# A change to a kernel

A Trainium2 kernel in raw Bass. Each change is traced through the code before it is run; then its result is given, and at the end why.

## The inputs

From the reference program:

~~~python
D_MODEL = 1024
BATCH = 1
SEQ = 512
DEPTH = 2
DEC_BATCH = 8
DEC_SEQ = 8
PAST_LEN = 4096
PAGE_SIZE = 128
CONV_WIDTH = 512
CONV_K = 3
RET_HEADS = 4
RET_DK = 128
RET_DV = 256
RET_QK_WIDTH = RET_HEADS * RET_DK
RET_V_WIDTH = RET_HEADS * RET_DV
RET_CHUNK = 128
MEM_LEN = 256
MEM_HEADS = 4
MEM_HEAD_DIM = 128
MEM_WIDTH = MEM_HEADS * MEM_HEAD_DIM
N_BRANCH = 3
D_FF = 4 * D_MODEL
ROPE_BASE = 10000.0
LN_EPS = 1e-5
GN_EPS = 1e-6
DEEPNORM_ALPHA = (2 * DEPTH) ** 0.25
DEEPNORM_BETA = (8 * DEPTH) ** -0.25
SPLITS = (CONV_WIDTH, CONV_WIDTH, CONV_WIDTH, RET_QK_WIDTH, RET_QK_WIDTH,
          RET_V_WIDTH, RET_V_WIDTH, MEM_WIDTH, N_BRANCH * D_MODEL)
IN_WIDTH = sum(SPLITS)
kernel_name = "hybrid_conv_retention_memory_deepnorm_step"
_drawn_inputs = setup_inputs
def setup_inputs(seed: int = 0) -> dict:
    key = jax.random.key(seed)
    ks = jax.random.split(key, 24)
    f32 = jnp.float32
    nrm = lambda k, shape, scale: jax.random.normal(k, shape, f32) * scale
    return {
        "x_prompt": nrm(ks[0], (BATCH, SEQ, D_MODEL), 1.0),
        "x_sample": nrm(ks[1], (DEC_BATCH, DEC_SEQ, D_MODEL), 1.0),
        "cache_mem_k": nrm(ks[2], (DEPTH, DEC_BATCH, MEM_LEN, MEM_HEADS, MEM_HEAD_DIM), 1.0),
        "cache_mem_v": nrm(ks[3], (DEPTH, DEC_BATCH, MEM_LEN, MEM_HEADS, MEM_HEAD_DIM), 1.0),
        "state_conv": nrm(ks[4], (DEPTH, DEC_BATCH, CONV_K - 1, CONV_WIDTH), 1.0),
        "state_ret": nrm(ks[5], (DEPTH, DEC_BATCH, RET_HEADS, RET_DK, RET_DV), RET_DK ** -0.5),
        "mem_prompt": nrm(ks[6], (BATCH, MEM_LEN, D_MODEL), 1.0),
        "w_in": nrm(ks[7], (DEPTH, D_MODEL, IN_WIDTH), D_MODEL ** -0.5),
        "b_gate": nrm(ks[8], (DEPTH, N_BRANCH * D_MODEL), 0.02),
        "conv_w": nrm(ks[9], (DEPTH, CONV_K, CONV_WIDTH), CONV_K ** -0.5),
        "ret_gn_g": 1.0 + nrm(ks[10], (DEPTH, RET_V_WIDTH), 0.02),
        "w_conv_out": nrm(ks[11], (DEPTH, CONV_WIDTH, D_MODEL), CONV_WIDTH ** -0.5),
        "w_ret_out": nrm(ks[12], (DEPTH, RET_V_WIDTH, D_MODEL), RET_V_WIDTH ** -0.5),
        "w_mem_out": nrm(ks[13], (DEPTH, MEM_WIDTH, D_MODEL), MEM_WIDTH ** -0.5),
        "w_out": nrm(ks[14], (DEPTH, D_MODEL, D_MODEL), DEEPNORM_BETA * D_MODEL ** -0.5),
        "w_mem_kv": nrm(ks[15], (DEPTH, D_MODEL, 2 * MEM_WIDTH), D_MODEL ** -0.5),
        "ln1_g": 1.0 + nrm(ks[16], (DEPTH, D_MODEL), 0.02),
        "ln1_b": nrm(ks[17], (DEPTH, D_MODEL), 0.02),
        "w_up": nrm(ks[18], (DEPTH, D_MODEL, D_FF), D_MODEL ** -0.5),
        "w_down": nrm(ks[19], (DEPTH, D_FF, D_MODEL), DEEPNORM_BETA * D_FF ** -0.5),
        "ln2_g": 1.0 + nrm(ks[20], (DEPTH, D_MODEL), 0.02),
        "ln2_b": nrm(ks[21], (DEPTH, D_MODEL), 0.02),
    }
def setup_inputs(seed=0):
    import zlib
    import numpy as np
    out = dict(_drawn_inputs(seed))
    spreads = {}
    factors = {'b_gate': 8.0, 'ret_gn_g': 8.0}
    for name, (base, spread) in spreads.items():
        noise = np.random.default_rng([zlib.crc32(name.encode()), seed]).standard_normal(out[name].shape)
        drawn = base * np.exp(spread * noise) if base else spread * noise
        out[name] = __import__('jax').numpy.asarray(drawn.astype(out[name].dtype))
    for name, factor in factors.items():
        out[name] = (out[name] * factor).astype(out[name].dtype)
    return out
~~~

## The kernel

This version passes the check below. Parts that the changes do not touch are left out, as marked.

~~~python
import numpy as np
import concourse.bass as bass
from concourse import mybir
F32 = mybir.dt.float32
F32R = mybir.dt.float32r
ALU = mybir.AluOpType
ACT = mybir.ActivationFunctionType
AX = mybir.AxisListType
DEPTH = 2
D = 1024
SEQ, NB, TS = 512, 8, 8
NS = NB * TS
N = NS + SEQ
HALF = N // 2
P = 128
KT = D // P
CW, H, DK, DV, ML = 512, 4, 128, 256, 256
CHUNK = 128
NCH = SEQ // CHUNK
ALPHA = (2 * DEPTH) ** 0.25
LN_EPS, GN_EPS = 1e-5, 1e-6
ATT_SCALE = P ** -0.5
RET_SCALE = DK ** -0.5
LOG_G = [float(np.log1p(-np.exp2(-5.0 - h))) for h in range(H)]
G_CHUNK = [float(np.exp(CHUNK * g)) for g in LOG_G]
G_TS = [float(np.exp(TS * g)) for g in LOG_G]
PAD = NB * (TS + 2) + SEQ + 2
C_CB, C_CC, C_CH, C_RQ, C_MQ, C_GATE = 0, 512, 1024, 1536, 4608, 5120
T_RQK, T_RV, T_RG, T_RO, T_KV, T_MQ, T_CC, T_CH, T_CB = 0, 8, 16, 24, 40, 48, 52, 56, 60
T_AM, T_WO, T_FF, TILES = 64, 96, 104, 168
STATE_RING = 5
KV_RING = 5
SHIFT_TILES = 3
RING = 4
PIECE = KT * P
K_COS = 0
K_SIN = K_COS + N
K_DMP = K_SIN + N
K_DMS = K_DMP + H * P
K_QDP = K_DMS + H * NS
K_QDS = K_QDP + H * P
K_KDP = K_QDS + H * NS
K_KDS = K_KDP + H
K_ID = K_KDS + H * NB
K_MEAN = K_ID + P
K_ALL = K_MEAN + P
V_BG, V_GN, V_CONV, V_LG1, V_LB1, V_LG2, V_LB2 = 0, 24, 32, 44, 52, 60, 68
V_ALL = 76
SIDE = [[], [], [], []]
# ... lines 50 to 70 left out
def use(l, bank, tag):
    return l * len(SIDE[bank]) + SIDE[bank].index(tag) + 1
def layers(nc, xT, memT, kT_cache, v_cache, conv_state, ret_state, w_in, w_conv_out, w_ret_out,
# ... lines 74 to 76 left out
    def place(name, shape, dt, offset=None):
        size = 4 * int(np.prod(shape[1:]))
        if offset is None:
            offset, at[0] = at[0], at[0] + (size + 31) // 32 * 32
        return nc.alloc_sbuf_tensor_at(name, shape, dt, offset=offset)
    def here():
        return at[0]
# ... lines 84 to 86 left out
    x_hi = place("x_hi", [P, KT, N], F32R)
    x_lo = place("x_lo", [P, KT, N], F32R)
# ... lines 89 to 101 left out
    S = place("S", [P, H, DV], F32, a_r + 8192)
# ... lines 103 to 111 left out
    def c_at(name, shape, dt, first):
        return place(name, shape, dt, a_c + 4 * first)
# ... lines 114 to 137 left out
    shift = c_at("shift", [P, N], F32, 9728)
    racc, dacc, sqacc, var, inv = (place(n, [P, N], F32, a_g + 4 * N * i)
                                   for i, n in enumerate(("racc", "dacc", "sqacc", "var", "inv")))
    sq = place("sq", [P, 2, N], F32, a_g + 20 * N)
# ... lines 142 to 158 left out
    per_d = table_sb[:, K_MEAN:K_MEAN + P]
    def const3(first, a, b, p=P):
        return table_sb[0:p, first:first + a * b].rearrange("p (a b) -> p a b", a=a)
    def vcol(i):
        return vec[:, i:i + 1]
    def s_in(b):
        b %= STATE_RING
        return s_in_c[:, b, :, :] if b < 2 else s_in_g[:, :, :] if b == 2 else s_in_v[:, b - 3, :, :]
    def kv_slot(i):
        i %= KV_RING
        return kv_c[:, i, :] if i < 2 else kv_z[:, i - 2, :] if i < 4 else kv_g[:, :]
    gp = nc.alloc_psum_tensor("gp", [P, 4, 512], F32)
    qb = nc.alloc_psum_tensor("qb", [P, 4, 512], F32)
    def pair(par):
        return gp[:, 2 * par:2 * par + 2, 0:HALF]
    def halves(ap):
        return ap.rearrange("p (a b) -> p a b", a=2)
    sem = nc.alloc_semaphore
    split_done = sem("split_done")
    tile_done = sem("tile_done")
    pair_free = [sem(f"pair_free{i}") for i in range(2)]
    stage_full = [sem(f"stage_full{i}") for i in range(RING)]
    hi_done = sem("hi_done")
    split_begun = sem("split_begun")
    side_full = [sem(f"side_full{i}") for i in range(4)]
    side_free = [sem(f"side_free{i}") for i in range(4)]
    dve_step = sem("dve_step")
    act_step = sem("act_step")
    table_in, x_in, vec_in, hist_in, mem_in = (sem(n) for n in ("table_in", "x_in", "vec_in", "hist_in", "mem_in"))
    s_in_full = [sem(f"s_in_full{i}") for i in range(STATE_RING)]
    s_out_done = [sem(f"s_out_done{i}") for i in range(STATE_RING)]
    values_done = sem("values_done")
    oT_ready = sem("oT_ready")
    kv_full = [sem(f"kv_full{i}") for i in range(KV_RING)]
    kv_used = sem("kv_used")
# ... lines 194 to 213 left out
    sum_ready = sem("sum_ready")
    shift_in = sem("shift_in")
    d_ready = sem("d_ready")
    sq_ready = sem("sq_ready")
    sq_added = sem("sq_added")
# ... lines 219 to 222 left out
    y1_ready = sem("y1_ready")
    xh_in = sem("xh_in")
    r_ready = sem("r_ready")
    relu_in = sem("relu_in")
    hid_ready = sem("hid_ready")
    km_out, st_out, tail_out, y_out = sem("km_out"), sem("st_out"), sem("tail_out"), sem("y_out")
    def filled(eng, l, bank, tag):
        eng.wait_ge(side_full[bank], use(l, bank, tag))
    def drained(eng, l, bank, tag):
        eng.wait_ge(side_free[bank], use(l, bank, tag) + 1)
    def tile_is_done(eng, l, t):
        eng.wait_ge(tile_done, l * TILES + t + 1 + RING)
# ... lines 235 to 237 left out
    def _(sp):
        def load(l, t, slot, src):
            sp.wait_ge(split_done, l * TILES + t + 1)
            rows = src.shape[0] * src.shape[1] // P
            sp.dma_start(stage[:, slot, 0:rows * P].rearrange("p (k c) -> p k c", k=rows),
                         src.rearrange("l (k p) c -> p (l k) c", p=P)).then_inc(stage_full[slot], 16)
        def four(l, t, w, col, rows=slice(0, D)):
            for i in range(4):
                load(l, t + i, i, w[bass.ds(l, 1), rows, bass.ds(col + i * P, P)])
        with sp.Fori(0, DEPTH) as l:
            with sp.Fori(0, 6) as j:
                four(l, j * 4 + T_RQK, w_in, j * 512 + C_RQ)
            with sp.Fori(0, 2) as j:
                four(l, j * 8 + T_RO, w_in, j * 512 + C_GATE + D)
                four(l, j * 8 + T_RO + 4, w_ret_out, j * 512)
            with sp.Fori(0, 2) as j:
                four(l, j * 4 + T_KV, w_mem_kv, j * 512)
            four(l, T_MQ, w_in, C_MQ)
            four(l, T_CC, w_in, C_CC)
            with sp.Fori(0, 2) as j:
                four(l, j * 4 + T_CH, w_in, j * (C_CB - C_CH) + C_CH)
            for br, w in ((0, w_conv_out), (1, w_mem_out)):
                with sp.Fori(0, 2) as j:
                    four(l, j * 8 + T_AM + 16 * br, w_in, j * 512 + C_GATE + 2 * D * br)
                    four(l, j * 8 + T_AM + 16 * br + 4, w, j * 512, slice(0, CW))
            with sp.Fori(0, 2) as j:
                four(l, j * 4 + T_WO, w_out, j * 512)
            with sp.Fori(0, 4) as g:
                with sp.Fori(0, 2) as j:
                    four(l, g * 16 + j * 4 + T_FF, w_up, g * D + j * 512)
                with sp.Fori(0, 2) as j:
                    four(l, g * 16 + j * 4 + T_FF + 8, w_down, j * 512, bass.ds(g * D, D))
        sp.wait_ge(r_ready, DEPTH * 16)
        sp.dma_start(yT.rearrange("(k p) n -> p k n", p=P), r[:, :, :]).then_inc(y_out, 16)
        sp.wait_ge(y_out, 16)
        sp.wait_ge(km_out, 32 * DEPTH)
        sp.wait_ge(st_out, 16 * DEPTH)
        sp.wait_ge(tail_out, 16 * DEPTH)
        for i in range(STATE_RING):
            sp.wait_ge(s_out_done[i], 16 * state_loads(i) * DEPTH)
    @block.gpsimd
    def _(pool):
        pool.sem_inc(split_done, RING)
        def split_four(l, first):
            n = l * TILES + first
            for s in range(RING):
                pool.wait_ge(tile_done, n + s + 1)
                pool.wait_ge(stage_full[s], l * (TILES * 4) + first * 4 + 16)
                pool.sem_inc(split_begun, 1)
                nc.gpsimd.tensor_scalar(w_hi[:, s, :], stage[:, s, :], 1.0, 1.0, ALU.mult, ALU.mult).then_inc(hi_done, 1)
                pool.wait_ge(hi_done, n + s + 1)
                nc.gpsimd.tensor_tensor(w_lo[:, s, :], stage[:, s, :], w_hi[:, s, :].bitcast(F32),
                                        ALU.subtract).then_inc(split_done, 1)
        def centre(l, x):
            pool.wait_ge(rest_in, l * 4 + 2 * x + 1)
            for k in range(2, KT):
                nc.gpsimd.tensor_tensor(r[:, k, :], r[:, k, :], racc[:, :], ALU.subtract).then_inc(centred_p, 1)
        with pool.Fori(0, DEPTH) as l:
            with pool.Fori(0, T_FF // RING) as it:
                split_four(l, it * RING)
            centre(l, 0)
            with pool.Fori(0, (TILES - T_FF) // RING) as it:
                split_four(l, it * RING + T_FF)
            centre(l, 1)
    @block.tensor
    def _(pe):
        mm = nc.tensor.matmul
        pe.sem_inc(tile_done, RING)
        def product(l, t, half_t, i, hi, lo, nk=KT, wait_k=None):
            pe.wait_ge(split_done, l * TILES + t + 1 + RING)
            pe.wait_ge(pair_free[i % 2], l * (TILES // 2) + half_t + 1)
            n, last = 0, None
            for k in range(nk):
                if wait_k is not None:
                    wait_k(k)
                for w, x in ((w_hi, hi), (w_hi, lo), (w_lo, hi)):
                    for half in range(2):
                        last = mm(gp[:, 2 * (i % 2) + half, 0:HALF], w[:, i % 4, k * P:(k + 1) * P],
                                  x(k, half), start=(n == 0), stop=(n == 3 * nk - 1))
                    n += 1
            last.then_inc(tile_done, 1)
        def tiles_of(buf, first=None):
            def get(k, half):
                if first is None:
                    return buf[:, k, half * HALF:(half + 1) * HALF]
                return buf[:, bass.ds(first + k, 1), half * HALF:(half + 1) * HALF].rearrange("p a b -> p (a b)")
            return get
        X = (tiles_of(x_hi), tiles_of(x_lo))
        B = (tiles_of(b_hi), tiles_of(b_lo))
        M = (tiles_of(m_hi), tiles_of(m_lo))
        def take(l, bank, tag):
            pe.wait_ge(side_free[bank], use(l, bank, tag))
        def f32(out, lhsT, rhs, start=True, stop=True, shared=False):
            return mm(out, lhsT, rhs, start=start, stop=stop, **({"skip_group_check": True} if shared else {}))
        def transpose(out, in_, p=P):
            return nc.tensor.transpose(out, in_, ident[0:p, 0:p])
        def flip(out, in_, p=P):
            return f32(out, in_, ident[0:p, 0:p])
        pe.wait_ge(table_in, 16)
        with pe.Fori(0, DEPTH) as l:
            for i in range(8):
                product(l, T_RQK + i, (T_RQK + i) // 2, i, *X,
                        wait_k=(lambda k: pe.wait_ge(x_ready, l * 16 + k + 1)) if i == 0 else None)
            with pe.Fori(0, 2) as j:
                for i in (0, 2):
# ... lines 343 to 355 left out
                                n += 1
                        if t == 4:
                            last.then_inc(values_done, 1)
                    last.then_inc(tile_done, 2)
            def swish(i):
                product(l, T_RG + i, (T_RG + i) // 2, i, *X)
            pe.wait_ge(rot_done, l * 8 + 8 + 2)
            pe.wait_ge(v_ready, l * 8 + 8)
            for c in range(NCH):
                cols = slice(NS + c * P, NS + (c + 1) * P)
                take(l, 0, ("sc", c))
                for h in range(H):
                    last = f32(qb[:, 0, h * P:(h + 1) * P], kT[:, h, cols], qT[:, h, cols])
                last.then_inc(side_full[0], 1)
                take(l, 1, ("kt", c))
                for h in range(H):
                    last = transpose(qb[:, 1, h * P:(h + 1) * P], kT[:, h, cols])
                last.then_inc(side_full[1], 1)
                swish(2 * c)
                drained(pe, l, 0, ("sc", c))
                for bank in (2, 3):
                    take(l, bank, ("o", c))
                    for h in (2 * bank - 4, 2 * bank - 3):
                        out = qb[:, bank, (h % 2) * DV:(h % 2 + 1) * DV]
                        last = f32(out, sc[:, h, :], v[:, c + 1, h * DV:(h + 1) * DV], stop=(c == 0))
                        if c > 0:
                            last = f32(out, qd[:, h, :], S[:, h, :], start=False)
                    last.then_inc(side_full[bank], 1)
                drained(pe, l, 1, ("kt", c))
                for bank in (0, 1):
# ... lines 386 to 397 left out
            def sample_out(h):
                return qb[0:NS, 2 + h // 2, (h % 2) * DV:(h % 2 + 1) * DV]
            def ret_gate(i):
                product(l, T_RO + i, (T_RO + i) // 2, i, *X)
# ... lines 402 to 476 left out
            Z = (tiles_of(b_hi, 0), tiles_of(b_lo, 0))
            Y = (tiles_of(b_hi, 4), tiles_of(b_lo, 4))
            def conv(*tiles):
                for n in tiles:
                    product(l, T_AM + n, (T_AM + n) // 2, n, *(Z if n // 4 % 2 else X), nk=4 if n // 4 % 2 else KT)
            pe.wait_ge(mq_ready, l * 4 + 4)
            pe.wait_ge(km_ready, l * 8 + 8)
            def qk(h):
                b0 = 2 * (h % 2)
                for bank in (0, 1):
                    take(l, b0 + bank, ("qk", h))
                    for t in (2 * bank, 2 * bank + 1):
                        last = f32(qb[:, b0 + bank, (t % 2) * ML:(t % 2 + 1) * ML],
                                   mq[:, h, NS + t * P:NS + (t + 1) * P], km[:, h, :])
                    last.then_inc(side_full[b0 + bank], 1)
            def pt(h):
                b0 = 2 * (h % 2)
                pe.wait_ge(p_ready, l * 5 + h + 1)
                for m in (0, 1):
                    take(l, b0 + m, ("pt", h))
                    for t in range(4):
                        last = transpose(qb[:, b0 + m, t * P:(t + 1) * P], pr[:, h % 2, t, m * P:(m + 1) * P])
                    last.then_inc(side_full[b0 + m], 1)
            def pv(h):
                b0 = 2 * (h % 2)
                drained(pe, l, b0, ("pt", h))
                drained(pe, l, b0 + 1, ("pt", h))
                for m in (0, 1):
                    last = f32(qb[:, b0, :], vm[:, m, h * P:(h + 1) * P], pT[:, m, :], start=(m == 0), stop=(m == 1))
                last.then_inc(side_full[b0], 1)
# ... lines 507 to 545 left out
            for n in range(2 * H):
                m, h = n // H, n % H
                last = flip(qb[:, 0, n * NS:(n + 1) * NS], pr_s[0:NS, h, m * P:(m + 1) * P], NS)
            last.then_inc(side_full[0], 1)
            conv(12)
            drained(pe, l, 0, ("pt", "s"))
            take(l, 1, ("pv", "s"))
            for b in range(NB):
# ... lines 554 to 557 left out
                for h in range(H):
                    for m in range(2):
                        last = f32(qb[:, 1, h * NS + b * TS:h * NS + (b + 1) * TS],
                                   kv_slot(i)[:, m * CW + h * P:m * CW + (h + 1) * P],
                                   pT_s[:, m, h, b * TS:(b + 1) * TS], start=(m == 0), stop=(m == 1))
                last.then_inc(side_full[1] if b == NB - 1 else kv_used, 1)
            conv(14, 15)
            with pe.Fori(0, 2) as j:
                for i in range(4):
                    product(l, j * 8 + T_AM + 16 + i, j * 4 + (T_AM + 16 + i) // 2, i, *X)
                drained(pe, l, 1, ("pv", "s"))
                for i in range(4):
                    product(l, j * 8 + T_AM + 20 + i, j * 4 + (T_AM + 20 + i) // 2, i, *Y, nk=4)
            def average(tag, banks, *parts):
                for n, (wait, rows) in enumerate(parts):
                    wait()
                    for half, bank in enumerate(banks):
                        if n == 0:
                            take(l, bank, tag)
                        last = f32(qb[:, bank, 0:HALF], per_d, rows[:, half * HALF:(half + 1) * HALF],
                                   start=(n == 0), stop=(n == len(parts) - 1))
                        if n == len(parts) - 1:
                            last.then_inc(side_full[bank], 1)
            def norm_shift(x):
                average(("shift", x), (0, 1), (lambda: pe.wait_ge(sum_ready, l * 4 + 2 * x + 1), racc))
            def norm_stats(x):
                average(("mean", x), (0, 1), (lambda: pe.wait_ge(sum_ready, l * 4 + 2 * x + 2), dacc),
                        (lambda: pe.wait_ge(d_ready, l * 16 + 8 * x + 8), r[:, KT - 1, :]))
                average(("sq", x), (2, 3), (lambda: pe.wait_ge(sq_added, l * 12 + 6 * x + 6), sqacc),
                        (lambda: pe.wait_ge(sq_ready, l * 16 + 8 * x + 8), sq[:, (KT - 1) % 2, :]))
            for i in range(8):
                if i == SHIFT_TILES + 1:
                    norm_shift(0)
                product(l, T_WO + i, (T_WO + i) // 2, i, *M,
                        wait_k=(lambda k: pe.wait_ge(m_ready, l * 8 + k + 1)) if i == 0 else None)
            norm_stats(0)
            def mlp(g, last):
                for i in range(8):
                    product(l, g * 16 + T_FF + i, g * 8 + (T_FF + i) // 2, i, *X,
                            wait_k=(lambda k: pe.wait_ge(x_ready, l * 16 + 8 + k + 1)) if i == 0 else None)
                for i in range(8):
                    if last and i == SHIFT_TILES + 1:
                        norm_shift(1)
                    product(l, g * 16 + T_FF + 8 + i, g * 8 + (T_FF + 8 + i) // 2, i, *B,
                            wait_k=(lambda k: pe.wait_ge(hid_ready, l * 32 + g * 8 + k + 1 + 2)) if i == 0 else None)
            with pe.Fori(0, 3) as g:
                mlp(g, False)
            mlp(3, True)
            norm_stats(1)
    @block.scalar
    def _(act):
        act_fn = nc.scalar.activation
        act.dma_start(table_sb[:, :], table).then_inc(table_in, 16)
        act.dma_start(r[:, :, :], xT.rearrange("(k p) n -> p k n", p=P)).then_inc(x_in, 16)
        def free_pair(ins, i):
            ins.then_inc(pair_free[i % 2], 1)
        def gate_tile(l, t, i, br, tile):
            tile_is_done(act, l, t)
            ins = act_fn(halves(gate[:, i, :]), pair(i % 2), ACT.Sigmoid, bias=vcol(V_BG + br * KT + tile))
            free_pair(ins, i)
        act.wait_ge(table_in, 16)
        with act.Fori(0, DEPTH) as l:
            act.wait_ge(x_ready, l * 16 + 8)
            act.dma_start(vec[:, :], vectors[bass.ds(l, 1), :, :].rearrange("l p c -> (l p) c")).then_inc(vec_in, 16)
            act.dma_start(hist[:, :, :, :].rearrange("p a b c -> p (a b c)"),
                          conv_state[bass.ds(l, 1), :, :].rearrange("l p c -> (l p) c")).then_inc(hist_in, 16)
            for i in range(8):
                tile_is_done(act, l, T_RQK + i)
# ... lines 626 to 632 left out
            def state_in(b):
                act.dma_start(s_in(b), ret_state[bass.ds(l, 1), b, :, :, :].rearrange("l h d e -> d (l h) e")
                              ).then_inc(s_in_full[b % STATE_RING], 16)
            for b in range(3):
                state_in(b)
            for i in range(4):
                cols = slice(i * 2 * P, (i + 1) * 2 * P)
                act.wait_ge(values_done, l * 4 + i + 1)
                act_fn(v[:, 1:5, cols], gp[:, 0:2, :].rearrange("p a (b c) -> p (a b) c", b=2), ACT.Copy).then_inc(v_ready, 1)
                act.wait_ge(v_ready, l * 8 + 2 * i + 1)
                act.sem_inc(pair_free[0], 1)
# ... lines 644 to 647 left out
            def sigmoid(i):
                tile_is_done(act, l, T_RG + i)
                if i >= 2:
                    act.wait_ge(pair_free[i % 2], l * (TILES // 2) + (T_RG + i - 2) // 2 + 2)
                act_fn(halves(tmp[:, i % 2, :]), pair(i % 2), ACT.Sigmoid).then_inc(sig_in, 1)
            def root(c, p):
                act.wait_ge(var_in, l * 5 + c + 1)
                act_fn(sd[0:p, :], ve[0:p, :], ACT.Sqrt).then_inc(std_in, 1)
# ... lines 656 to 718 left out
            def cache_in(i):
                src = (kT_cache[bass.ds(l, 1), i, :, :].rearrange("l p c -> (l p) c") if i < NB else
                       v_cache[bass.ds(l, 1), i - NB, :, :].rearrange("l (m p) c -> p (l m) c", p=P))
                dst = kv_slot(i) if i < NB else kv_slot(i).rearrange("p (m c) -> p m c", m=2)
                act.dma_start(dst, src).then_inc(kv_full[i % KV_RING], 16)
            def cache_next(i):
                old = i - KV_RING
                if old == NB - 1:
                    filled(act, l, 3, ("qk", "s"))
                else:
                    act.wait_ge(kv_used, l * 14 + old + 1 - (old >= NB))
                cache_in(i)
            for i in range(KV_RING):
                cache_in(i)
            def conv_gate(n):
                gate_tile(l, T_AM + n, n % 4, 0, n // 8 * 4 + n % 4)
            def exps(n, banks, width, p, out):
                act.wait_ge(nb_ready, l * 5 + n + 1)
                for t in range(4):
                    ins = act_fn(out[0:p, t, :], qb[0:p, banks[t // 2], (t % 2) * ML:(t % 2 + 1) * ML], ACT.Exp,
                                 bias=nb[0:p, n % 2, t:t + 1], scale=ATT_SCALE, accum_out=rs[0:p, n % 2, t:t + 1])
                    if t % 2:
                        ins.then_inc(side_free[banks[t // 2]], 1)
            def head_exps(h):
                b0 = 2 * (h % 2)
                exps(h, (b0, b0 + 1), ML, P, pr[:, h % 2, :, :])
            def transposed(h):
                b0 = 2 * (h % 2)
                for m in range(2):
                    filled(act, l, b0 + m, ("pt", h))
                    if m == 0 and h > 0:
                        filled(act, l, 2 - b0, ("pv", h - 1))
                    act_fn(pT[:, m, :], qb[:, b0 + m, :], ACT.Copy).then_inc(side_free[b0 + m], 1)
# ... lines 752 to 784 left out
            def norm(x):
                for bank in (0, 1):
                    filled(act, l, bank, ("shift", x))
                act_fn(halves(shift[:, :]), qb[:, 0:2, 0:HALF], ACT.Copy, scale=KT / SHIFT_TILES).then_inc(shift_in, 1)
                act.wait_ge(shift_in, l * 2 + x + 1)
                for bank in (0, 1):
                    act.sem_inc(side_free[bank], 1)
                for k in range(KT):
                    act.wait_ge(d_ready, l * 16 + 8 * x + k + 1)
                    if k >= 2:
                        act.wait_ge(sq_added, l * 12 + 6 * x + max(1, k - 2))
                    act_fn(sq[:, k % 2, :], r[:, k, :], ACT.Square).then_inc(sq_ready, 1)
                    if k == KT - 2:
                        act_fn(warm[:, :], per_d[:, 0:1], ACT.Sqrt)
                for bank in (0, 1):
                    filled(act, l, bank, ("mean", x))
                act.wait_ge(sum_ready, l * 4 + 2 * x + 2)
                act_fn(halves(racc[:, :]), qb[:, 0:2, 0:HALF], ACT.Copy).then_inc(rest_in, 1)
                act_fn(halves(shift[:, :]), qb[:, 0:2, 0:HALF], ACT.Square).then_inc(rest_in, 1)
                act.wait_ge(lvar_in, l * 2 + x + 1)
                act_fn(var[:, :], var[:, :], ACT.Sqrt).then_inc(lstd_in, 1)
                b = (V_LB1, V_LB2)[x]
                for k in range(KT):
                    act.wait_ge(y1_ready, l * 16 + 8 * x + k + 1)
                    act_fn(x_hi[:, k, :], r[:, k, :], ACT.Identity, bias=vcol(b + k)).then_inc(xh_in, 1)
                for k in range(KT):
                    act.wait_ge(x_ready, l * 16 + 8 * x + 8 + k + 1)
                    ins = act_fn(r[:, k, :], r[:, k, :], ACT.Identity, bias=vcol(b + k))
                    if x == 0:
                        ins.then_inc(act_step, 1)
                        act.wait_ge(act_step, k + 1)
                        ins = act_fn(r[:, k, :], r[:, k, :], ACT.Copy, scale=ALPHA)
                    ins.then_inc(r_ready, 1)
            act.sem_clear(act_step)
            norm(0)
            with act.Fori(0, 4) as g:
                for i in range(8):
                    tile_is_done(act, l, g * 16 + T_FF + i)
                    act.wait_ge(hid_ready, l * 32 + g * 8 + i + 1)
                    act_fn(halves(relu[:, i % 2, :]), pair(i % 2), ACT.Relu).then_inc(relu_in, 1)
                    act.wait_ge(relu_in, l * 32 + g * 8 + i + 1)
                    act.sem_inc(pair_free[i % 2], 1)
            norm(1)
            act.wait_ge(r_ready, l * 16 + 16)
    @block.vector
    def _(dve):
        vec_ = nc.vector
        steps = [0]
        def link(ins):
            steps[0] += 1
            ins.then_inc(dve_step, 1)
            dve.wait_ge(dve_step, steps[0])
        def split(hi, lo, x):
            link(vec_.tensor_copy(hi, x))
            return vec_.tensor_tensor(lo, x, hi.bitcast(F32), ALU.subtract)
        for i in range(2):
            dve.sem_inc(pair_free[i], 1)
        for i in range(4):
            dve.sem_inc(side_free[i], 1)
        dve.sem_inc(rot_done, 2)
        dve.sem_inc(hid_ready, 2)
        dve.wait_ge(x_in, 16)
        for k in range(KT):
            split(x_hi[:, k, :], x_lo[:, k, :], r[:, k, :]).then_inc(x_ready, 1)
        dve.wait_ge(table_in, 16)
        dve.wait_ge(x_ready, 8)
        with dve.Fori(0, DEPTH) as l:
            dve.sem_clear(dve_step)
            steps[0] = 0
            for i in range(8):
# ... lines 855 to 857 left out
                link(vec_.tensor_tensor(rot[:, i % 2, 1, :], rot[:, i % 2, 1, :], table_sb[:, K_SIN:K_SIN + N], ALU.mult))
                vec_.tensor_tensor(dst, rot[:, i % 2, 0, :], rot[:, i % 2, 1, :], ALU.add).then_inc(rot_done, 1)
            def swish(i):
                dve.wait_ge(sig_in, l * 8 + i + 1)
                vec_.scalar_tensor_tensor(halves(sil[:, i, :]), pair(i % 2), vcol(V_GN + i), halves(tmp[:, i % 2, :]),
                                          ALU.mult, ALU.mult).then_inc(pair_free[i % 2], 1)
            dve.wait_ge(vec_in, l * 16 + 16)
            def group_norm(c, p, between=lambda: None):
                for h in range(H):
                    if h % 2 == 0:
# ... lines 868 to 895 left out
                def state():
                    for bank in (0, 1):
                        filled(dve, l, bank, ("kv", c))
                        for h in (2 * bank, 2 * bank + 1):
                            ins = vec_.scalar_tensor_tensor(S[:, h, :], S[:, h, :], G_CHUNK[h],
                                                            qb[:, bank, (h % 2) * DV:(h % 2 + 1) * DV], ALU.mult, ALU.add)
                        ins.then_inc(side_free[bank], 1)
# ... lines 903 to 905 left out
            def gated(k):
                if k == 0:
                    dve.wait_ge(oT_ready, l * 8 + 8)
                    dve.wait_ge(pair_free[1], l * (TILES // 2) + (T_RG + 7) // 2 + 2)
                t = tmp[:, k % 2, 0:SEQ]
                link(vec_.tensor_tensor(t, oT[:, k, NS:N], sil[:, k, NS:N], ALU.mult))
                split(b_hi[:, k, NS:N], b_lo[:, k, NS:N], t).then_inc(b_ready, 1)
# ... lines 913 to 996 left out
            def maxima(n, view, p):
                link(vec_.reduce_max(mx[0:p, n % 2, :], view, axis=AX.X))
                vec_.tensor_scalar(nb[0:p, n % 2, :], mx[0:p, n % 2, :], -ATT_SCALE, None, ALU.mult).then_inc(nb_ready, 1)
            def scores(b0, p):
                return qb[0:p, b0:b0 + 2, :].rearrange("p a (b c) -> p (a b) c", b=2)
            def normalise(n, buf, p):
                link(vec_.reciprocal(ri[0:p, n % 2, :], rs[0:p, n % 2, :]))
                for t in range(4):
                    ins = vec_.tensor_scalar(buf[0:p, t, :], buf[0:p, t, :], ri[0:p, n % 2, t:t + 1], None, ALU.mult)
                ins.then_inc(p_ready, 1)
            def head_max(h):
                for bank in (0, 1):
                    filled(dve, l, 2 * (h % 2) + bank, ("qk", h))
                maxima(h, scores(2 * (h % 2), P), P)
            def head_norm(h):
                for bank in (0, 1):
                    drained(dve, l, 2 * (h % 2) + bank, ("qk", h))
                normalise(h, pr[:, h % 2, :, :], P)
            def head_out(h):
                b0 = 2 * (h % 2)
                filled(dve, l, b0, ("pv", h))
                link(vec_.tensor_copy(b_hi[:, 4 + h, NS:N], qb[:, b0, :]))
                vec_.tensor_tensor(b_lo[:, 4 + h, NS:N], qb[:, b0, :], b_hi[:, 4 + h, NS:N].bitcast(F32),
                                   ALU.subtract).then_inc(side_free[b0], 1)
            def branch_out(br, n):
                t, m, i = T_AM + 16 * br + 4 + n // 4 * 8 + n % 4, n, n % 4
                tile_is_done(dve, l, t)
                vec_.tensor_tensor(halves(tmp[:, i % 2, :]), pair(i % 2), halves(gate[:, i, :]),
                                   ALU.mult).then_inc(pair_free[i % 2], 1)
                dve.wait_ge(pair_free[i % 2], l * (TILES // 2) + t // 2 + 2)
                link(vec_.tensor_tensor(r[:, m, :], r[:, m, :], tmp[:, i % 2, :], ALU.add))
                if br == 1:
                    split(m_hi[:, m, :], m_lo[:, m, :], r[:, m, :]).then_inc(m_ready, 1)
# ... lines 1030 to 1062 left out
            link(vec_.tensor_copy(b_hi[:, 4:8, 0:NS], o4))
            vec_.tensor_tensor(b_lo[:, 4:8, 0:NS], o4, b_hi[:, 4:8, 0:NS].bitcast(F32), ALU.subtract).then_inc(side_free[1], 1)
            branch_out(0, 6)
            branch_out(0, 7)
            for n in range(KT):
                branch_out(1, n)
            dve.wait_ge(m_ready, l * 8 + 8)
            def statistics(x, m, link):
                d0, s0, q0 = l * 16 + 8 * x, l * 4 + 2 * x, l * 12 + 6 * x
                def centre(k):
                    vec_.tensor_tensor(r[:, k, :], r[:, k, :], shift[:, :], ALU.subtract).then_inc(d_ready, 1)
                def add(k):
                    dve.wait_ge(d_ready, d0 + k + 1)
                    ins = vec_.tensor_tensor(dacc[:, :], dacc[:, :], r[:, k, :], ALU.add)
                    if k == KT - 2:
                        ins.then_inc(sum_ready, 1)
                    else:
                        link(ins)
                def add_square(k):
                    dve.wait_ge(sq_ready, d0 + k + 1)
                    if k > 1:
                        dve.wait_ge(sq_added, q0 + k - 1)
                    vec_.tensor_tensor(sqacc[:, :], sq[:, 0, :] if k == 1 else sqacc[:, :], sq[:, k % 2, :],
                                       ALU.add).then_inc(sq_added, 1)
                if m == 1:
                    link(vec_.tensor_tensor(racc[:, :], r[:, 0, :], r[:, 1, :], ALU.add))
                elif m == 2:
                    vec_.tensor_tensor(racc[:, :], racc[:, :], r[:, 2, :], ALU.add).then_inc(sum_ready, 1)
                elif m == 3:
                    dve.wait_ge(shift_in, l * 2 + x + 1)
                    dve.wait_ge(sum_ready, s0 + 1)
                    for k in range(SHIFT_TILES):
                        centre(k)
                    link(vec_.scalar_tensor_tensor(dacc[:, :], shift[:, :], -float(SHIFT_TILES), racc[:, :],
                                                   ALU.mult, ALU.add))
                elif m == 4:
                    centre(3)
                    centre(4)
                    add(3)
                    add(4)
                    add_square(1)
                elif m == 5:
                    centre(5)
                    add_square(2)
                    add(5)
                    add_square(3)
                    add_square(4)
                elif m == 6:
                    centre(6)
                    add_square(5)
                    add(6)
                    add_square(6)
                elif m == 7:
                    centre(7)
            for m in range(KT):
                t = T_WO + m
                tile_is_done(dve, l, t)
                vec_.scalar_tensor_tensor(halves(r[:, m, :]), halves(x_hi[:, m, :].bitcast(F32)), ALPHA, pair(m % 2),
                                          ALU.mult, ALU.add).then_inc(pair_free[m % 2], 1)
                dve.wait_ge(pair_free[m % 2], l * (TILES // 2) + t // 2 + 2)
                link(vec_.scalar_tensor_tensor(r[:, m, :], x_lo[:, m, :].bitcast(F32), ALPHA, r[:, m, :], ALU.mult, ALU.add))
                statistics(0, m, link)
            def norm(x):
                def centre(k):
                    vec_.tensor_tensor(r[:, k, :], r[:, k, :], racc[:, :], ALU.subtract).then_inc(centred, 1)
                dve.wait_ge(rest_in, l * 4 + 2 * x + 1)
                dve.wait_ge(sq_ready, l * 16 + 8 * x + 8)
                centre(0)
                for bank in (2, 3):
                    filled(dve, l, bank, ("sq", x))
                dve.wait_ge(rest_in, l * 4 + 2 * x + 2)
                vec_.scalar_tensor_tensor(halves(var[:, :]), qb[:, 2:4, 0:HALF], LN_EPS, halves(shift[:, :]),
                                          ALU.add, ALU.subtract).then_inc(lvar_in, 1)
                dve.wait_ge(lvar_in, l * 2 + x + 1)
                for bank in range(4):
                    dve.sem_inc(side_free[bank], 1)
                centre(1)
                dve.wait_ge(lstd_in, l * 2 + x + 1)
                link(vec_.reciprocal(inv[:, :], var[:, :]))
                g, b = ((V_LG1, V_LB1), (V_LG2, V_LB2))[x]
                def low(k):
                    dve.wait_ge(xh_in, l * 16 + 8 * x + k + 1)
                    vec_.scalar_tensor_tensor(x_lo[:, k, :], r[:, k, :], vcol(b + k), x_hi[:, k, :].bitcast(F32),
                                              ALU.add, ALU.subtract).then_inc(x_ready, 1)
                for k in range(KT):
                    if k < 2:
                        dve.wait_ge(centred, l * 4 + 2 * x + k + 1)
                    else:
                        dve.wait_ge(centred_p, l * 12 + 6 * x + k - 1)
                    vec_.scalar_tensor_tensor(r[:, k, :], r[:, k, :], vcol(g + k), inv[:, :], ALU.mult,
                                              ALU.mult).then_inc(y1_ready, 1)
                    if k:
                        low(k - 1)
                low(KT - 1)
            norm(0)
            base = steps[0]
            def group(g, first_step, last):
                n = [0]
                def glink(ins):
                    n[0] += 1
                    ins.then_inc(dve_step, 1)
                    dve.wait_ge(dve_step, first_step + n[0])
                for i in range(8):
                    dve.wait_ge(relu_in, l * 32 + g * 8 + i + 1)
                    t = relu[:, i % 2, :]
                    glink(vec_.tensor_tensor(t, t, t, ALU.mult))
                    glink(vec_.tensor_copy(b_hi[:, i, :], t))
                    vec_.tensor_tensor(b_lo[:, i, :], t, b_hi[:, i, :].bitcast(F32), ALU.subtract).then_inc(hid_ready, 1)
                dve.wait_ge(r_ready, l * 16 + 8)
                for m in range(KT):
                    tile_is_done(dve, l, g * 16 + T_FF + 8 + m)
                    vec_.tensor_tensor(halves(r[:, m, :]), halves(r[:, m, :]), pair(m % 2), ALU.add).then_inc(pair_free[m % 2], 1)
                    if last:
                        dve.wait_ge(pair_free[m % 2], l * (TILES // 2) + g * 8 + (T_FF + 8 + m) // 2 + 2)
                        statistics(1, m, glink)
                return n[0]
            with dve.Fori(0, 3) as g:
# ... lines 1180 to 1186 left out
def state_loads(slot):
    return len(range(slot, NB, STATE_RING))
def kv_loads(slot):
    return len(range(slot, 2 * NB, KV_RING))
def shape_table():
    t = np.zeros((P, K_ALL), np.float32)
    pos = np.concatenate([np.tile(4096 + np.arange(TS), NB), np.arange(SEQ)]).astype(np.float32)
# ... lines 1194 to 1213 left out
def kernel(**inputs):
# ... lines 1215 to 1218 left out
    def columns(x):
        return x.reshape(DEPTH, -1, P).transpose(0, 2, 1)
# ... lines 1221 to 1237 left out
    args = [nc.dram_tensor(f"in_{n}", x.shape, F32, kind="ExternalInput").ap() for n, x in ins.items()]
    args += [nc.dram_tensor(f"out_{n}", s, F32, kind="ExternalOutput").ap() for n, s in outs.items()]
# ... lines 1240 to 1250 left out
~~~

## The check

Each version is built for the chip and then run in the instruction-level simulator with its race detector on. The run must end, and the outputs must be finite and agree with the reference within bounds. A version can fail by a data race, a semaphore race, a deadlock, NaN or inf, wrong values, a read of memory that it has not written, or a refusal by the build. The simulator fills memory that was never written with NaN and refuses most reads of bytes that still belong to an earlier tile.

## Change 1, to the kernel above

~~~diff
--- before.py
+++ after.py
@@ -184,7 +184,8 @@
     side_free = [sem(f"side_free{i}") for i in range(4)]
     dve_step = sem("dve_step")
     act_step = sem("act_step")
-    table_in, x_in, vec_in, hist_in, mem_in = (sem(n) for n in ("table_in", "x_in", "vec_in", "hist_in", "mem_in"))
+    table_in, vec_in, hist_in, mem_in = (sem(n) for n in ("table_in", "vec_in", "hist_in", "mem_in"))
+    x_in = [sem(f"x_in{k}") for k in range(KT)]
     s_in_full = [sem(f"s_in_full{i}") for i in range(STATE_RING)]
     s_out_done = [sem(f"s_out_done{i}") for i in range(STATE_RING)]
     values_done = sem("values_done")
@@ -267,9 +268,10 @@
                     four(l, g * 16 + j * 4 + T_FF, w_up, g * D + j * 512)
                 with sp.Fori(0, 2) as j:
                     four(l, g * 16 + j * 4 + T_FF + 8, w_down, j * 512, bass.ds(g * D, D))
-        sp.wait_ge(r_ready, DEPTH * 16)
-        sp.dma_start(yT.rearrange("(k p) n -> p k n", p=P), r[:, :, :]).then_inc(y_out, 16)
-        sp.wait_ge(y_out, 16)
+        for k in range(KT):
+            sp.wait_ge(r_ready, DEPTH * 16 - KT + k + 1)
+            sp.dma_start(yT[k * P:(k + 1) * P, :], r[:, k, :]).then_inc(y_out, 16)
+        sp.wait_ge(y_out, 16 * KT)
         sp.wait_ge(km_out, 32 * DEPTH)
         sp.wait_ge(st_out, 16 * DEPTH)
         sp.wait_ge(tail_out, 16 * DEPTH)
@@ -333,7 +335,6 @@
             return nc.tensor.transpose(out, in_, ident[0:p, 0:p])
         def flip(out, in_, p=P):
             return f32(out, in_, ident[0:p, 0:p])
-        pe.wait_ge(table_in, 16)
         with pe.Fori(0, DEPTH) as l:
             for i in range(8):
                 product(l, T_RQK + i, (T_RQK + i) // 2, i, *X,
@@ -359,6 +360,7 @@
                     last.then_inc(tile_done, 2)
             def swish(i):
                 product(l, T_RG + i, (T_RG + i) // 2, i, *X)
+            pe.wait_ge(table_in, 16)
             pe.wait_ge(rot_done, l * 8 + 8 + 2)
             pe.wait_ge(v_ready, l * 8 + 8)
             for c in range(NCH):
@@ -568,23 +570,29 @@
                 drained(pe, l, 1, ("pv", "s"))
                 for i in range(4):
                     product(l, j * 8 + T_AM + 20 + i, j * 4 + (T_AM + 20 + i) // 2, i, *Y, nk=4)
-            def average(tag, banks, *parts):
-                for n, (wait, rows) in enumerate(parts):
-                    wait()
-                    for half, bank in enumerate(banks):
-                        if n == 0:
-                            take(l, bank, tag)
-                        last = f32(qb[:, bank, 0:HALF], per_d, rows[:, half * HALF:(half + 1) * HALF],
-                                   start=(n == 0), stop=(n == len(parts) - 1))
-                        if n == len(parts) - 1:
-                            last.then_inc(side_full[bank], 1)
+            def average(banks, rows, start=True, stop=True):
+                for half, bank in enumerate(banks):
+                    last = f32(qb[:, bank, 0:HALF], per_d, rows[:, half * HALF:(half + 1) * HALF], start=start, stop=stop)
+                    if stop:
+                        last.then_inc(side_full[bank], 1)
             def norm_shift(x):
-                average(("shift", x), (0, 1), (lambda: pe.wait_ge(sum_ready, l * 4 + 2 * x + 1), racc))
+                pe.wait_ge(sum_ready, l * 4 + 2 * x + 1)
+                for bank in (0, 1):
+                    take(l, bank, ("shift", x))
+                average((0, 1), racc)
             def norm_stats(x):
-                average(("mean", x), (0, 1), (lambda: pe.wait_ge(sum_ready, l * 4 + 2 * x + 2), dacc),
-                        (lambda: pe.wait_ge(d_ready, l * 16 + 8 * x + 8), r[:, KT - 1, :]))
-                average(("sq", x), (2, 3), (lambda: pe.wait_ge(sq_added, l * 12 + 6 * x + 6), sqacc),
-                        (lambda: pe.wait_ge(sq_ready, l * 16 + 8 * x + 8), sq[:, (KT - 1) % 2, :]))
+                pe.wait_ge(sum_ready, l * 4 + 2 * x + 2)
+                for bank in (0, 1):
+                    take(l, bank, ("mean", x))
+                average((0, 1), dacc, stop=False)
+                pe.wait_ge(sq_added, l * 12 + 6 * x + 6)
+                for bank in (2, 3):
+                    take(l, bank, ("sq", x))
+                average((2, 3), sqacc, stop=False)
+                pe.wait_ge(d_ready, l * 16 + 8 * x + 8)
+                average((0, 1), r[:, KT - 1, :], start=False)
+                pe.wait_ge(sq_ready, l * 16 + 8 * x + 8)
+                average((2, 3), sq[:, (KT - 1) % 2, :], start=False)
             for i in range(8):
                 if i == SHIFT_TILES + 1:
                     norm_shift(0)
@@ -607,15 +615,15 @@
     @block.scalar
     def _(act):
         act_fn = nc.scalar.activation
+        for k in range(KT):
+            act.dma_start(r[:, k, :], xT[k * P:(k + 1) * P, :]).then_inc(x_in[k], 16)
         act.dma_start(table_sb[:, :], table).then_inc(table_in, 16)
-        act.dma_start(r[:, :, :], xT.rearrange("(k p) n -> p k n", p=P)).then_inc(x_in, 16)
         def free_pair(ins, i):
             ins.then_inc(pair_free[i % 2], 1)
         def gate_tile(l, t, i, br, tile):
             tile_is_done(act, l, t)
             ins = act_fn(halves(gate[:, i, :]), pair(i % 2), ACT.Sigmoid, bias=vcol(V_BG + br * KT + tile))
             free_pair(ins, i)
-        act.wait_ge(table_in, 16)
         with act.Fori(0, DEPTH) as l:
             act.wait_ge(x_ready, l * 16 + 8)
             act.dma_start(vec[:, :], vectors[bass.ds(l, 1), :, :].rearrange("l p c -> (l p) c")).then_inc(vec_in, 16)
@@ -804,10 +812,7 @@
                 act.wait_ge(lvar_in, l * 2 + x + 1)
                 act_fn(var[:, :], var[:, :], ACT.Sqrt).then_inc(lstd_in, 1)
                 b = (V_LB1, V_LB2)[x]
-                for k in range(KT):
-                    act.wait_ge(y1_ready, l * 16 + 8 * x + k + 1)
-                    act_fn(x_hi[:, k, :], r[:, k, :], ACT.Identity, bias=vcol(b + k)).then_inc(xh_in, 1)
-                for k in range(KT):
+                def residual(k):
                     act.wait_ge(x_ready, l * 16 + 8 * x + 8 + k + 1)
                     ins = act_fn(r[:, k, :], r[:, k, :], ACT.Identity, bias=vcol(b + k))
                     if x == 0:
@@ -815,6 +820,13 @@
                         act.wait_ge(act_step, k + 1)
                         ins = act_fn(r[:, k, :], r[:, k, :], ACT.Copy, scale=ALPHA)
                     ins.then_inc(r_ready, 1)
+                for k in range(KT):
+                    act.wait_ge(y1_ready, l * 16 + 8 * x + k + 1)
+                    act_fn(x_hi[:, k, :], r[:, k, :], ACT.Identity, bias=vcol(b + k)).then_inc(xh_in, 1)
+                    if x == 1 and k >= 2:
+                        residual(k - 2)
+                for k in range(KT - 2 if x == 1 else 0, KT):
+                    residual(k)
             act.sem_clear(act_step)
             norm(0)
             with act.Fori(0, 4) as g:
@@ -843,8 +855,8 @@
             dve.sem_inc(side_free[i], 1)
         dve.sem_inc(rot_done, 2)
         dve.sem_inc(hid_ready, 2)
-        dve.wait_ge(x_in, 16)
         for k in range(KT):
+            dve.wait_ge(x_in[k], 16)
             split(x_hi[:, k, :], x_lo[:, k, :], r[:, k, :]).then_inc(x_ready, 1)
         dve.wait_ge(table_in, 16)
         dve.wait_ge(x_ready, 8)
@@ -1071,6 +1083,9 @@
                 d0, s0, q0 = l * 16 + 8 * x, l * 4 + 2 * x, l * 12 + 6 * x
                 def centre(k):
                     vec_.tensor_tensor(r[:, k, :], r[:, k, :], shift[:, :], ALU.subtract).then_inc(d_ready, 1)
+                def shifted(k):
+                    dve.wait_ge(d_ready, d0 + k)
+                    dve.sem_inc(d_ready, 1)
                 def add(k):
                     dve.wait_ge(d_ready, d0 + k + 1)
                     ins = vec_.tensor_tensor(dacc[:, :], dacc[:, :], r[:, k, :], ALU.add)
@@ -1091,36 +1106,39 @@
                 elif m == 3:
                     dve.wait_ge(shift_in, l * 2 + x + 1)
                     dve.wait_ge(sum_ready, s0 + 1)
-                    for k in range(SHIFT_TILES):
+                    for k in range(SHIFT_TILES + 1):
                         centre(k)
                     link(vec_.scalar_tensor_tensor(dacc[:, :], shift[:, :], -float(SHIFT_TILES), racc[:, :],
                                                    ALU.mult, ALU.add))
                 elif m == 4:
-                    centre(3)
-                    centre(4)
+                    shifted(4)
                     add(3)
                     add(4)
                     add_square(1)
                 elif m == 5:
-                    centre(5)
+                    shifted(5)
                     add_square(2)
                     add(5)
                     add_square(3)
                     add_square(4)
                 elif m == 6:
-                    centre(6)
+                    shifted(6)
                     add_square(5)
                     add(6)
                     add_square(6)
                 elif m == 7:
-                    centre(7)
+                    shifted(7)
+            def less_shift(m, link):
+                if m > SHIFT_TILES:
+                    link(vec_.tensor_tensor(r[:, m, :], r[:, m, :], shift[:, :], ALU.subtract))
             for m in range(KT):
                 t = T_WO + m
+                link(vec_.tensor_scalar(r[:, m, :], x_hi[:, m, :].bitcast(F32), ALPHA, None, ALU.mult))
+                link(vec_.scalar_tensor_tensor(r[:, m, :], x_lo[:, m, :].bitcast(F32), ALPHA, r[:, m, :], ALU.mult, ALU.add))
+                less_shift(m, link)
                 tile_is_done(dve, l, t)
-                vec_.scalar_tensor_tensor(halves(r[:, m, :]), halves(x_hi[:, m, :].bitcast(F32)), ALPHA, pair(m % 2),
-                                          ALU.mult, ALU.add).then_inc(pair_free[m % 2], 1)
+                vec_.tensor_tensor(halves(r[:, m, :]), halves(r[:, m, :]), pair(m % 2), ALU.add).then_inc(pair_free[m % 2], 1)
                 dve.wait_ge(pair_free[m % 2], l * (TILES // 2) + t // 2 + 2)
-                link(vec_.scalar_tensor_tensor(r[:, m, :], x_lo[:, m, :].bitcast(F32), ALPHA, r[:, m, :], ALU.mult, ALU.add))
                 statistics(0, m, link)
             def norm(x):
                 def centre(k):
@@ -1170,6 +1188,8 @@
                     vec_.tensor_tensor(b_lo[:, i, :], t, b_hi[:, i, :].bitcast(F32), ALU.subtract).then_inc(hid_ready, 1)
                 dve.wait_ge(r_ready, l * 16 + 8)
                 for m in range(KT):
+                    if last:
+                        less_shift(m, glink)
                     tile_is_done(dve, l, g * 16 + T_FF + 8 + m)
                     vec_.tensor_tensor(halves(r[:, m, :]), halves(r[:, m, :]), pair(m % 2), ALU.add).then_inc(pair_free[m % 2], 1)
                     if last:
~~~

### Trace

1. The diff, in order.
 - Semaphores: `x_in` becomes `KT`=8 semaphores.
 - SP: y leaves in 8 DMAs of `r[:, k, :]`, `y_out` totals 128.
 - PE: `wait_ge(table_in, 16)` moves from before the loop to after the value tiles.
 - PE: `average` and `norm_stats` are rewritten. Banks 0,1 and 2,3 are opened first and closed later.
 - ACT: x arrives in 8 DMAs, the table follows, and the `table_in` wait is gone.
 - ACT: for `x == 1` `residual(k - 2)` is interleaved with the `x_hi` writes.
 - DVE: per-tile `x_in[k]` waits, `shifted`, `less_shift`, `centre` over 4 tiles, and `r[:, m, :]` preloaded with ALPHA·x before the tile wait. The last MLP group gains `less_shift`.

2. Input load. DMA k fills `r[:, k, :]` and adds 16 to `x_in[k]`. DVE waits for 16 on that same semaphore, then splits tile k. One DMA per semaphore means a full 16 says all bytes landed. `xT[k*P:(k+1)*P, :]` is [128, 576], like the destination. For k=0, 3 and 7 the rows are 0..127, 384..511 and 896..1023. Seven more semaphores join a list below the 256 on the core, of which some are reserved.

3. Output. For k=0 SP waits `r_ready` ≥ 32-8+1 = 25, for k=3 28, for k=7 32. ACT adds 8 per norm: layer 0 ends at 16, layer 1 norm 0 at 24, and layer 1 norm 1 gives 25..32 in tile order. The increments ride on the activations that write `r[:, k, :]`, and ACT is strict FIFO. Later residuals write other tiles. The DMAs share `y_out`, but the only wait is for the total 128, which no partial completion can reach.

4. Does PE touch the table before its new wait? The first eight products use `w_hi`, `w_lo`, `x_hi`, `x_lo`. The value tiles are partly left out (343 to 355). The `ident` transposes and `per_d` matmuls that are printed all come after the wait. In layer 1 `table_in` still reads 16.

5. Does ACT read the table unguarded? Its printed read is `act_fn(warm[:, :], per_d[:, 0:1], ACT.Sqrt)` in `norm`. ACT's `sigmoid(i)` waits for tile T_RG+i, which PE produces after its own `table_in` wait, so everything from the sigmoids on is ordered behind the table. Lines 626 to 632 and 644 to 647 run earlier and are not printed; they are not guessed at. `x_ready` ≥ 8 alone would not cover them, because DVE raises it before its table wait.

6. `norm_stats`, x=0, l=0. PE waits `sum_ready` ≥ 2, takes banks 0,1 and opens with `dacc`. It then waits `sq_added` ≥ 6, takes banks 2,3 and opens with `sqacc`. It waits `d_ready` ≥ 8 and closes 0,1, then waits `sq_ready` ≥ 8 and closes 2,3. Each bank holds one open group, and `first_mm` clears only its own bank, so no partial sum is lost. The takes per bank keep the order shift, mean and sq, so `use` still counts right. `side_full` rises once per bank, on the `stop` matmul.

7. Can the earlier `sq_added` wait hang? The value 6 comes from `add_square(6)` at m=6, which needs `sq_ready` 7. ACT's Square of k=6 needs `d_ready` 7, given by `shifted(6)`, and `sq_added` 4, given by `add_square(4)` at m=5. DVE's tile waits need only products that PE issued before `norm_stats`. Banks 2,3 were freed earlier, and banks 0,1 are freed by ACT's `sem_inc` after `shift_in`. None of these needs the waiting PE.

8. `d_ready` by hand, d0=0. At m=3 `centre(0..3)` gives 1..4. At m=4 `shifted(4)` waits 4 and adds, giving 5; `add(3)` waits 4 and `add(4)` waits 5. At m=5, 6 and 7 the waits are 5, 6 and 7, and the results 6, 7 and 8. For x=1 d0=8 and it ends at 16, matching `l * 16`. A `sem_inc` is a sequencer action, not a completion signal. Is `r[:, 4, :]` complete when it fires? The add carries `pair_free[0]`, and DVE waits `pair_free` ≥ t//2+2: for t=100, 52, which is the start value 1 plus 51 releases. That wait precedes `statistics` in both callers.

9. Preload in the WO loop. `dve.wait_ge(m_ready, l * 8 + 8)` precedes it, so the last splits have finished reading `r`. All eight tiles of `r` already held branch sums, so no aliased live data can be destroyed. The two ALPHA steps are linked, `less_shift` is linked, then the PSUM add follows. `tensor_scalar` has SBUF operands, and the add has one PSUM input, which VectorE allows.

10. Is `shift` valid when `less_shift(4)` reads it? Statistics at m=3 waited `shift_in` ≥ l*2+x+1, and m=4 follows on DVE. For m=0..3 nothing is subtracted there. PE's `norm_shift` needs only `racc` from m=2, so no cycle arises. ACT later overwrites `shift` with Square, after `filled` mean, which needs `d_ready` 8 and thus `shifted(7)`, behind the linked `less_shift(7)`.

11. Arithmetic. `racc` = r0+r1+r2 unshifted, `dacc` = racc − 3·shift, then shifted r3..r6 by `add`, and shifted r7 by PE. Each tile is shifted exactly once: 0..3 in `centre`, 4..7 in `less_shift`. In squares, `add_square(1)` joins slots 0 and 1. k=7 lands in slot 1 after `sq_added` 5, when k=5 has been consumed.

12. Last MLP group. `less_shift(m)` now precedes the tile wait. Has group 2's write of `r[:, m, :]` finished? DVE has waited `relu_in` for group 3, ACT waited for those up tiles, and PE's products for them waited on `pair_free` from group 2's tiles 6 and 7 and all before. That orders it. Only m=4..7 add links, four more inside `n[0]`, which the group returns. Groups 0 to 2 keep a constant 24 links. Lines 1180 to 1186, which consume the count, are left out; the existing `statistics(1, m, glink)` already made the last count differ.

13. Interleaved residual, x=1. At k=2 ACT waits for y1(2), writes `x_hi` 2, then waits for low(0). DVE issues y1(0), y1(1), low(0), y1(2), so low(0) is already ahead. At k=7 it needs low(5), issued before y1(6). The tail runs k=6 and 7. `residual(k)` rewrites `r[:, k, :]` only after `x_ready` says low(k) has read it, and ACT's own `x_hi` read fed that low through `xh_in`. `act_step` is untouched for x=1.

14. Weighing. No printed line yields a race, a stuck wait or a wrong number. The riskiest new access is ACT and PE reading `r[:, 4..7, :]` behind a bare `sem_inc(d_ready)`. It is closed by `dve.wait_ge(pair_free[m % 2], ...)` before `statistics`. What remains is the unseen ACT lines before the sigmoids, now without a direct table wait. The forecast is that the version should pass.

Verdict before the run: it passes the check (chance of passing: 89 in 100).

### Result

The version passed the check.

## Why change 1 passed

A near version failed with a data race:

~~~text
RaceCondition: Single-core race (core 0)
READ(r_59) without proper synchronization with prior op WRITE(r_59) which is DVE instruction #424, but this READ is only synchronized with DVE instructions through #423.
Prior Instruction I-9984 : DVE TensorTensor wait:S[pair_free0]>=R[DVE_tmp_9981] out=[dt.float32@r_59_set+1728:[[4608, 128], [1, 576]]] in=[dt.float32@r_59_set+1728:[[4608, 128], [1, 576]], dt.float32@shift_96_set:[[576, 128], [1, 576]]] op=AluOpType.subtract  update:S[d_ready]++1
[cut]
~~~

From that version to this one:

~~~diff
--- before.py
+++ after.py
@@ -1084,4 +1084,7 @@
                 def centre(k):
                     vec_.tensor_tensor(r[:, k, :], r[:, k, :], shift[:, :], ALU.subtract).then_inc(d_ready, 1)
+                def shifted(k):
+                    dve.wait_ge(d_ready, d0 + k)
+                    dve.sem_inc(d_ready, 1)
                 def add(k):
                     dve.wait_ge(d_ready, d0 + k + 1)
@@ -1104,16 +1107,15 @@
                     dve.wait_ge(shift_in, l * 2 + x + 1)
                     dve.wait_ge(sum_ready, s0 + 1)
-                    for k in range(SHIFT_TILES):
+                    for k in range(SHIFT_TILES + 1):
                         centre(k)
                     link(vec_.scalar_tensor_tensor(dacc[:, :], shift[:, :], -float(SHIFT_TILES), racc[:, :],
                                                    ALU.mult, ALU.add))
                 elif m == 4:
-                    centre(3)
-                    dve.sem_inc(d_ready, 1)
+                    shifted(4)
                     add(3)
                     add(4)
                     add_square(1)
                 elif m == 5:
-                    dve.sem_inc(d_ready, 1)
+                    shifted(5)
                     add_square(2)
                     add(5)
@@ -1121,10 +1123,10 @@
                     add_square(4)
                 elif m == 6:
-                    dve.sem_inc(d_ready, 1)
+                    shifted(6)
                     add_square(5)
                     add(6)
                     add_square(6)
                 elif m == 7:
-                    dve.sem_inc(d_ready, 1)
+                    shifted(7)
             def less_shift(m, link):
                 if m > SHIFT_TILES:
~~~

The change could most easily have broken in the `d_ready` count. `less_shift` has already shifted tiles 4 to 7, so their share is a bare `dve.sem_inc(d_ready, 1)`, which no instruction's completion carries. The Trainium skill, on PSUM, gives the deciding rule: the sequencer runs such an increment once earlier instructions are dispatched, not complete.

In the near version `centre(3)` was followed directly by that increment. With `d_ready` at d0+3, the bare increment could make d0+4 while `centre(3)` was still writing. A reader of tile 3 waits for exactly d0+4. The message fits: instruction #424 subtracts `shift` at offset 1728 = 3 × 576, updates `d_ready`, and carries the `pair_free0` wait of m = 4. The reader is cut off; likely it is ACT's Square of k = 3 or DVE's `add(3)`.

In the passing version `centre(3)` runs at m == 3, and `dve.wait_ge(d_ready, d0 + k)` in `shifted(4)` needs d0+4 before the bare increment. Only the four centres can supply that value, so all have finished. The later calls wait for 5, 6 and 7 above d0. Tile 4's own data is ordered by the linked subtraction and the `pair_free` wait before `statistics`. In the kernel before the change every `d_ready` increment rode on a subtraction.

On a chip. No chip run of this version is shown, and a pass in the simulator leaves that open.

The trace in hindsight. The forecast was right. Step 8 decided it: it ran `d_ready` through "`shifted(4)` waits 4 and adds, giving 5" and named the `sem_inc` hazard. It tested only whether tile 4 was complete, and never said that this wait stops the increment from standing in for `centre(3)`; step 14 likewise credits only the `pair_free` wait.

Step 12, "Groups 0 to 2 keep a constant 24 links": two `glink` calls for each of 8 tiles make 16.

Step 13, "low(5), issued before y1(6)": it is issued after y1(6) and before y1(7), which still precedes ACT's need at k = 7.

Steps 4, 5 and 12 left unseen lines open (343 to 355; 626 to 632 and 644 to 647; 1180 to 1186). The pass settles these for the simulator only.

To carry over. When a completion-carried increment is replaced by a bare `sem_inc` on the same semaphore, check that a wait or an explicit drain before it covers every earlier increment of that semaphore carried by a datapath instruction; otherwise the bare one can satisfy a wait meant for unfinished work.
